# A change to a kernel

A Trainium2 kernel in raw Bass. Each change is traced through the code before it is run; then its result is given, and at the end why.

## The inputs

From the reference program:

~~~python
D_MODEL = 1024
BATCH = 1
SEQ = 256
DEPTH = 2
MOBA_HEAD_DIM = 128
MOBA_HEADS = D_MODEL // (2 * MOBA_HEAD_DIM)
MOBA_BLOCK = 256
MOBA_TOPK = 3
MOBA_QBLOCK = 32
GLA_DV = 128
GLA_HEADS = D_MODEL // (2 * GLA_DV)
GLA_DK = GLA_DV // 2
GLA_GATE_RANK = 16
GLA_GATE_NORM = 16.0
GLA_CHUNK = 64
GDN_DK = 128
GDN_DV = 128
GDN_HEADS = D_MODEL // GDN_DV
GDN_CONV = 4
GDN_CHUNK = 64
RPE_BUCKETS = 32
RPE_MAX_DIST = 2048
N_EXPERTS = 64
TOP_K = 6
N_GROUPS = 8
TOPK_GROUPS = 4
D_EXPERT = 256
D_SHARED = 256
ROUTED_SCALE = 2.5
MOE_BLOCK = 128
DEEPNORM_ALPHA = float((2 * DEPTH) ** 0.25)
DEEPNORM_BETA = float((8 * DEPTH) ** -0.25)
LN_EPS = 1e-5
NORM_EPS = 1e-6
N_EVEN = (DEPTH + 1) // 2
N_ODD = DEPTH // 2
MOBA_W = MOBA_HEADS * MOBA_HEAD_DIM
GLA_QK_W = GLA_HEADS * GLA_DK
GLA_V_W = GLA_HEADS * GLA_DV
EVEN_SPLITS = (MOBA_W, MOBA_W, MOBA_W, GLA_QK_W, GLA_QK_W, GLA_V_W, GLA_V_W, GLA_GATE_RANK)
EVEN_IN = sum(EVEN_SPLITS)
EVEN_MIX = MOBA_W + GLA_V_W
GRID_W = 64
def setup_inputs(seed=0):
    out = dict(first_inputs(seed))
    for name, value in second_inputs(seed + 1).items():
        if name != "x":
            out[name + "_2"] = value
    return out
def setup_inputs(seed=0):
    import zlib
    import numpy as np
    out = dict(_drawn_inputs(seed))
    spreads = {}
    factors = {'rpe_bias': 4.466,
     'ev_gk_w2': 4.68,
     'ev_gk_b': 8.0,
     'ev_norm': 8.0,
     'od_a_log': 3.877,
     'od_dt_bias': 3.18,
     'od_norm': 21.715,
     'ctx_2': 5.701,
     'b_mod_2': 5.454,
     'pool_scale_2': 5.573,
     'q_norm_g_2': 8.0,
     'k_norm_g_2': 8.0,
     'hy_conv_b_2': 8.0,
     'hy_b1_2': 8.0,
     'hy_b2_2': 5.433,
     'hy_freq_2': 8.0}
    for name, (base, spread) in spreads.items():
        noise = np.random.default_rng([zlib.crc32(name.encode()), seed]).standard_normal(out[name].shape)
        drawn = base * np.exp(spread * noise) if base else spread * noise
        out[name] = jnp.asarray(drawn.astype(out[name].dtype))
    for name, factor in factors.items():
        out[name] = (out[name] * factor).astype(out[name].dtype)
    return out
~~~

## The kernel

This version passes the check below. Parts that the changes do not touch are left out, as marked.

~~~python
import math
from contextlib import ExitStack
import numpy as np
import concourse.bass as bass
from concourse import mybir
F32 = mybir.dt.float32
ACT = mybir.ActivationFunctionType
ALU = mybir.AluOpType
AX = mybir.AxisListType
D = 1024
T = 256
NE = 64
ALPHA = float(4 ** 0.25)
FIXED = 4
TURN = "SS" + "QP" * 3 + "P" + "QP" * 6 + "Q"
BLOCKS = []
for kind in TURN:
    at = BLOCKS[-1][0] + BLOCKS[-1][1] if BLOCKS else 0
    BLOCKS.append((at, 4, 32) if kind == "Q" else (at, 2, 64))
# ... lines 20 to 22 left out
def shape_constants():
# ... lines 24 to 33 left out
    key = np.where(np.arange(NE) < FIXED, 1e6 - 1e5 * np.arange(NE), 63.0 - np.arange(NE))
    rank, rows, light = np.zeros(NE), np.zeros(NE), 0
    heavy = FIXED
    for kind, (p0, n, r) in zip(TURN, BLOCKS):
        for x in range(p0, p0 + n):
            rows[x] = r
            rank[x] = x if kind == "S" else 0
    for kind, (p0, n, r) in zip(TURN, BLOCKS):
        for x in range(p0, p0 + n):
# ... lines 43 to 45 left out
    for kind, (p0, n, r) in zip(TURN, BLOCKS):
        for x in range(p0, p0 + n):
            if kind == "Q":
                rank[x], light = light, light + 1
    blk["krow"] = np.broadcast_to(key, (128, NE))
    blk["rank"] = np.broadcast_to(rank, (128, NE))
    blk["rows"] = np.broadcast_to(rows, (128, NE))
    col = np.zeros((128, 2))
    col[0:NE, 0] = key
    col[0:NE, 1] = 128 * np.arange(NE)
# ... lines 56 to 128 left out
    at, cols, lo = {}, 0, 0
    for n in order:
        at[n] = (cols, blk[n].shape[1])
        cols += blk[n].shape[1]
        if n == first[-1]:
            lo = cols
# ... lines 135 to 147 left out
class Ticks:
# ... lines 149 to 160 left out
    def arrive(self, s, *key):
        self.n[s] = self.n.get(s, 0) + 16
        self.ev.table["landed", key] = (self.ev.sem(s), self.n[s])
        return self.ev.sem(s), 16
# ... lines 165 to 180 left out
        before = self.freed.get(b, ())
# ... lines 182 to 193 left out
        before = self.held.get(s)
# ... lines 195 to 198 left out
def build(nc, A, out, at, lo, tab_at):
    ctx = ExitStack()
    with ctx:
# ... lines 202 to 209 left out
        P, C, V, G, Q = (Ticks(ev, n) for n in ("pe", "act", "dve", "pool", "sp"))
        on = ev.at
# ... lines 212 to 230 left out
        order = sb("order", [1, 2, NE], mybir.dt.int32)
# ... lines 232 to 236 left out
        scr = nc.dram_tensor("scr_tab", [4, 512], F32, kind="Internal")
# ... lines 238 to 246 left out
        conv_w, colv, hyf = F("conv"), F("cols"), F("hyf")
# ... lines 248 to 286 left out
        def place(s):
            return wbuf[:, s, :] if s < 6 else (S(7, 2048), S(8, 2048), flat(wP[:, :, :]), S(1, 2048), S(2, 2048), misc,
                                                hma[:, 2, :], hma[:, 0, :], cst[:, lo:lo + 2048],
                                                cst[:, lo + 2048:lo + 4096])[s - 6]
        def unit(key, a, b):
            return place(slots.of.get(key, 0))[:, 0:a * b].rearrange("p (a b) -> p a b", b=b)
        def next_slot(e, key):
            s, before = slots.take(key)
            if before is not None:
                e.wait_ge(*on("used", before))
            return s
        def load(e, key, src):
            s = next_slot(e, key)
            e.dma_start(place(s)[:, 0:src.shape[1]], src).then_inc(*Q.arrive(f"w{s}", key))
# ... lines 301 to 303 left out
        def proj_f(e, key, n, rhs, freed_by, ready=None):
            u = unit(key, 8, n)
            p = fill_bank(e, key, freed_by)
            e.wait_ge(*on("landed", key))
# ... lines 308 to 315 left out
        def proj_t(e, key, n, lhs, freed_by, ready=None):
            u = unit(key, 8, n)
            p = fill_bank(e, key, freed_by)
            e.wait_ge(*on("landed", key))
# ... lines 320 to 329 left out
        def down(e, key, rhs, first, last):
            u = unit(key, 2, 1024)
            e.wait_ge(*on("landed", key))
            for kk in range(2):
                for j in range(8):
                    i = mm(e, Y(j), u[:, kk, j * 128:j * 128 + 128], rhs[kk], first and kk == 0 and j % 2 == 0,
                           last and kk == 1 and j % 2 == 1, True)
# ... lines 337 to 359 left out
        def out_pe(e, kind, src, ready, res, between=None, order=(0, 1, 2, 3)):
            take_y(e, ("y_res", res))
            for i, q in enumerate(order):
                if ready[q] is not None:
                    e.wait_ge(*on(*ready[q]))
                down(e, (kind, q), [src[:, 2 * q, :], src[:, 2 * q + 1, :]], i == 0, i == 3)
                if between is not None:
                    between(i)
        def out_rows_pe(e, kind, src, ready, res, between=None, order=(0, 1, 2, 3)):
            for i, q in enumerate(order):
# ... lines 370 to 374 left out
                for m in range(2):
                    for f in range(2):
                        for kk in range(2):
                            t = mm(e, YT(m, f), src[:, 2 * q + kk, m * 128:m * 128 + 128], u[:, kk, f * 512:f * 512 + 512],
                                   False, i == 3 and kk == 1, True)
# ... lines 380 to 390 left out
        def rows_pe(e, kind, cols, ready=None):
            for f in range(2):
# ... lines 393 to 395 left out
                for k in range(4):
                    j = 4 * f + k
                    t = mm(e, p[:, k * 128:k * 128 + 128], cols[:, j:j + 1].broadcast_to([128, 128]), ident, k == 0, k == 3,
# ... lines 399 to 407 left out
        def scale_dve(e, kind, q, res, rows):
            u = unit((kind, q), 2, 1024)
            e.wait_ge(*on("landed", (kind, q)))
# ... lines 411 to 425 left out
        def ada_steps(e, tasks):
            for n in tasks:
                c, total = TASKS[n][1], acc[:, n % 2, :]
                for k in range(8):
                    q, i = k // 2, k % 2
                    w = ada_at(n, q)[:, i * 1024:i * 1024 + 1024]
                    if i == 0:
                        e.wait_ge(*on("landed", ("ada", n, q)))
# ... lines 434 to 451 left out
        def ada_load(e, n, q, d, wait):
# ... lines 453 to 455 left out
            e.dma_start(ada_at(n, q), A["ada"][TASKS[n][0], q]).then_inc(*G.arrive(f"ada_w{(4 * n + q) % d}", ("ada", n, q)))
# ... lines 457 to 476 left out
        def ada_dve(e, n):
# ... lines 478 to 481 left out
            src, add = bank("ada_col", n)[:, 0:8], modb[:, r, :]
            if n not in WHOLE:
                src = bank("ada_col", n)[:, 256:512].rearrange("p (j t r) -> p j t r", j=2, t=4)[:, :, :, 0]
                dst, add = (x.rearrange("p (t j) -> p j t", j=2) for x in (dst, add))
            e.scalar_tensor_tensor(dst, src, one, add, ALU.add, ALU.add).then_inc(*V.up("mods", n))
# ... lines 487 to 493 left out
        def start_sp(e):
            e.dma_start(tab[:, :], A["table"]).then_inc(*Q.arrive("in_tab", "tab_in"))
            for n in range(2):
                for q in range(4):
                    e.dma_start(ada_at(n, q), A["ada"][n, q]).then_inc(*Q.arrive(f"in_a{4 * n + q}", ("ada", n, q)))
            e.dma_start(flat(xT[:, :, :]), A["xT"]).then_inc(*Q.arrive("in_x", "x"))
        def start_act(e):
            e.wait_ge(*on("landed", "tab_in"))
# ... lines 502 to 508 left out
        def start_dve(e):
# ... lines 510 to 513 left out
            e.wait_ge(*on("landed", "x"))
# ... lines 515 to 526 left out
        def rstd_act(e, kind, src, sq, eps, ready, rs, rs_free, between=None):
            for i in range(4):
                e.wait_ge(*on(*ready(i)))
                afn(e, sq[:, 2 * i:2 * i + 2, :], src[:, 2 * i:2 * i + 2, :], ACT.Square).then_inc(
# ... lines 531 to 583 left out
        def res_dve(e, kind, vi, l, hbase, hsec, f):
# ... lines 585 to 601 left out
            def turned(m):
                e.wait_ge(*on("n_t", kind, m, 0))
                for j in range(4):
                    o, p = slice(m * 128, m * 128 + 128), bank("n_t", kind, m, 0)[:, j * 128:j * 128 + 128]
# ... lines 606 to 676 left out
        def even_sp(e):
            for n, i in enumerate(E_ORDER):
                if n == 2:
                    e.dma_start(cst[:, 0:lo], A["consts"][:, 0:lo]).then_inc(*Q.arrive("in", "in"))
                load(e, ("e_proj", i), A["ev_glr"] if i == 12 else A["ev_in"][i])
            load_out(e, "e_out", A["ev_out"], E_OUT)
        def even_pool(e):
            e.wait_ge(*on("e_tabc"))
            e.dma_start(scr.ap(), rs_t[0:4, 0, :]).then_inc(*G.arrive("tab", "tab"))
            e.wait_ge(*on("landed", "tab"))
            for qt in range(2):
                src = bass.AP(scr, 128 * (1 - qt), [[1, 128], [512, 4], [1, 256]])
                e.dma_start(hank[:, qt, :, :], src).then_inc(*G.arrive("tab", "hank"))
        def even_pe(e):
# ... lines 691 to 694 left out
            def bias_pe():
                p = fill_bank(e, ("e_tab",), ("e_tabc",))
                e.wait_ge(*on("landed", "in"))
                mm(e, p[0:4, :], rpe33, K("hot")[0:33, :], True, True).then_inc(*P.up("e_tab"))
            def scores(h):
                for qt in range(2):
# ... lines 701 to 706 left out
                    if q == 0:
                        e.wait_ge(*on("landed", "hank"))
# ... lines 709 to 827 left out
        def even_act(e):
# ... lines 829 to 850 left out
            e.wait_ge(*on("landed", "in"))
# ... lines 852 to 870 left out
            rows_act(e, "r0", g_rows, (("landed", "tab"),))
# ... lines 872 to 883 left out
        def even_dve(e):
            def proj(i, dst, rows=128, cols=512, tokens=False):
                e.wait_ge(*on("e_proj", i))
                p = bank("e_proj", i)[0:rows, 0:cols]
# ... lines 888 to 1113 left out
        def by_row(v, q):
            p0, n, rows = BLOCKS[q]
            return v[:, :, p0:p0 + n].unsqueeze(3).broadcast_to([128, 2, n, rows])
        def of_block(v, q):
            return v.rearrange("p m (x r) -> p m x r", r=BLOCKS[q][2])
        def chosen_dve(e, l, q):
            p0, n, rows = BLOCKS[q]
            if q > 1:
                e.wait_ge(*on("m_xg", l, q - 2, 1))
            row = K("iota")[:, 0:rows].unsqueeze(1).unsqueeze(1).broadcast_to([128, 2, n, rows])
            e.tensor_tensor(of_block(m_G[q % 2], q), row, by_row(r_rk, q), ALU.is_equal).then_inc(*V.up("m_G", l, q))
        def shares_dve(e, l, q):
            if q > 1:
                e.wait_ge(*on("m_tt", l, q - 2))
            e.wait_ge(*on("m_G", l, q))
            e.tensor_tensor(of_block(m_PW[q % 2], q), of_block(m_G[q % 2], q), by_row(r_w, q), ALU.mult).then_inc(
                *V.up("m_PW", l, q))
        def gather_pe(e, l, q, half):
            p = fill_bank(e, ("m_xg", l, q, half), ("m_xl", l, q, half))
            e.wait_ge(*on("m_G", l, q))
            for kk in range(4):
                k = 4 * half + kk
                for m in range(2):
                    t = mm(e, p[:, kk * 128:kk * 128 + 128], n_tok[:, m, k * 128:k * 128 + 128], m_G[q % 2][:, m, :],
                           m == 0, m == 1)
            t.then_inc(*P.up("m_xg", l, q, half))
        def gather_act(e, l, q):
            e.wait_ge(*on("m_xg", l, q, 0))
            if q == 1:
                e.wait_ge(*on("m_shv", l, 1))
            for k in range(4):
                t = afn(e, m_xl[q % 2][:, k, :], bank("m_xg", l, q, 0)[:, k * 128:k * 128 + 128], ACT.Identity,
                        scale=comb[:, 2, k:k + 1], bias=comb[:, 3, k:k + 1])
            t.then_inc(*C.up("m_xl", l, q, 0))
        def gather_dve(e, l, q):
            e.wait_ge(*on("m_xg", l, q, 1))
            for k in range(4, 8):
                t = ts(e, m_xl[q % 2][:, k, :], bank("m_xg", l, q, 1)[:, (k - 4) * 128:(k - 4) * 128 + 128],
                       comb[:, 2, k:k + 1], comb[:, 3, k:k + 1], ALU.mult, ALU.add)
            t.then_inc(*V.up("m_xl", l, q, 1))
        def scatter_pe(e, l, q, m):
            for f in range(2):
                e.wait_ge(*on("m_ysc", l, q, f))
                t = mm(e, YT(m, f), m_tp[:, q % 2, 256 + m * 128:384 + m * 128], m_ys[:, q % 2, f * 512:f * 512 + 512],
                       False, q == NB - 1, True)
                if q == NB - 1:
                    t.then_inc(*P.up("y_out", f"m{l}", m, f))
            if m and q < NB - 1:
                t.then_inc(*P.up("m_y", l, q))
            elif m:
                P.also("m_y", l, q)
        def moe_sp(e, l, own, opening):
            out_of = [slots.ids[(slots.i + i) % NS] for i in range(NS)]
            opening = [(out_of[s[1]] if isinstance(s, tuple) else s, x) for s, x in opening]
            begin = [s for s, _ in own] + [s for s, _ in opening]
            cycle = [s for s, _ in own] + [13] + [s for s, _ in opening]
            slots.ids, slots.i = begin + cycle * 14, 0
            opens = dict([*own, *opening, (13, ("m_sh", l, 1, 1))])
            for s, x in opens.items():
                if x is not None:
                    slots.held.pop(s, None)
            def fill(key, src):
                s = next_slot(e, key)
                x = opens.pop(s, None)
                if x is not None:
                    e.wait_ge(*on(*x))
                e.dma_start(place(s)[:, 0:src.shape[1]], src).then_inc(*Q.arrive(f"w{s}", key))
            fill(("m_rt", l), A["router"][l])
            fill(("m_shg", l), A["sh_gu"][l, 0])
            fill(("m_shu", l), A["sh_gu"][l, 1])
            for q, (p0, n, rows) in enumerate(BLOCKS):
                if 0 <= q - SHARED_AT < 8:
                    j = q - SHARED_AT
                    if j > 1:
                        e.wait_ge(*on("m_shy", l, j - 2))
                    e.dma_start(flat(m_shd[j % 2]), A["sh_d"][l, j]).then_inc(*Q.arrive(f"shd{j % 2}", ("m_shd", l, j)))
                if p0 == FIXED:
                    e.wait_ge(*on("m_ord", l))
                rows_of = [bass.ds(0 if ev.dry else v, 128) for v in
                           ([128 * x for x in range(p0, p0 + n)] if p0 < FIXED else
                            [e.value_load(order[0:1, l, x:x + 1], min_val=0, max_val=128 * (NE - 1))
                             for x in range(p0, p0 + n)])]
# ... lines 1196 to 1202 stand in the diff
            p = fill_bank(e, ("m_cnt", l), ("m_key", l))
            e.wait_ge(*on("m_msk", l))
            for m in range(2):
                mm(e, p[0:64, 0:64], ones[:, 0:64], r_msk[:, m, :], m == 0, m == 1)
            for m in range(2):
                t = mm(e, p[0:64, 64:65], r_msk[:, m, :], ones[:, 0:1], m == 0, m == 1)
            t.then_inc(*P.up("m_cnt", l))
            p = fill_bank(e, ("m_rank", l), ("m_rT", l))
            mm(e, p[0:64, 0:128], r_msk[:, 0, :], K("before"), True, True)
            mm(e, p[0:64, 128:256], r_msk[:, 0, :], ones, True, False)
            mm(e, p[0:64, 128:256], r_msk[:, 1, :], K("before"), False, True)
            for m in range(2):
                t = tr(e, p[0:64, 256 + m * 128:384 + m * 128], r_msk[:, m, :])
            t.then_inc(*P.up("m_rank", l))
        def weights_pe(e, l):
            p = fill_bank(e, ("m_selt", l), ("m_sT", l))
            e.wait_ge(*on("m_selr", l))
            for m in range(2):
                t = tr(e, p[0:64, m * 128:m * 128 + 128], r_sel[:, m, :])
            t.then_inc(*P.up("m_selt", l))
        def order_pe(e, l):
            p = fill_bank(e, ("m_perm", l), ("m_tab", l))
            e.wait_ge(*on("m_pi", l))
            e.wait_ge(*on("m_rT", l))
            e.wait_ge(*on("m_sT", l))
            for m in range(2):
                mm(e, p[:, m * 64:m * 64 + 64], r_rT[:, m * 128:m * 128 + 128], r_pi, True, True)
            for m in range(2):
                mm(e, p[:, 128 + m * 64:192 + m * 64], r_sT[:, m * 128:m * 128 + 128], r_pi, True, True)
            mm(e, p[0:1, 256:320], K("kcol")[0:64, 1:2], r_pi, True, True).then_inc(*P.up("m_perm", l))
        def shared_pe(e, l, j):
            e.wait_ge(*on("m_shv", l, 1))
            e.wait_ge(*on("m_shs2", l, j))
            for m in range(2):
                for kk in range(2):
                    t = mm(e, YT(m, j // 4)[:, (j % 4) * 128:(j % 4) * 128 + 128], m_shh[:, kk, m * 128:m * 128 + 128],
                           m_shd[j % 2][:, kk, :], False, False, True)
            t.then_inc(*P.up("m_shy", l, j))
        def moe_pe(e, l, h):
            p = fill_bank(e, ("m_log", l), ("m_exp", l))
            u = unit(("m_rt", l), 8, 64)
            e.wait_ge(*on("landed", ("m_rt", l)))
            for m in range(2):
                for k in range(8):
                    if k % 4 == 0:
                        e.wait_ge(*on("n_h", h, m, k // 4))
                    t = mm(e, p[:, m * 64:m * 64 + 64], hT[:, k, m * 128:(m + 1) * 128], u[:, k, :], k == 0, k == 7)
            t.then_inc(*P.up("m_log", l))
            P.also("used", ("m_rt", l))
            def shared(m, half):
                key = (("m_shg", l), ("m_shu", l))[half]
                u = unit(key, 8, 256)
                e.wait_ge(*on("landed", key))
                for k in range(8):
                    t = mm(e, bank("m_sh", l, m)[:, half * 256:half * 256 + 256], u[:, k, m * 128:m * 128 + 128],
                           hT[:, k, :], k == 0, k == 7)
                t.then_inc(*P.up("m_sh", l, m, half))
                if m == 1:
                    P.also("used", key)
            fill_bank(e, ("m_sh", l, 0), ("m_shv", l, 0))
            shared(0, 0)
            shared(0, 1)
            ranks_pe(e, l)
            fill_bank(e, ("m_sh", l, 1), ("m_shv", l, 1))
            shared(1, 0)
            weights_pe(e, l)
            order_pe(e, l)
            shared(1, 1)
            take_yt(e, f"m{l}")
            for m in range(2):
                for f in range(2):
                    e.wait_ge(*on("n_x", h, m, f))
            gather_pe(e, l, 0, 0)
            add_x_pe(e)
            gather_pe(e, l, 0, 1)
            for q, (p0, n, rows) in enumerate(BLOCKS):
                es = range(p0, p0 + n)
                at = [slice(rows * i, rows * i + rows) for i in range(n)]
                p = fill_bank(e, ("m_gu", l, q), ("m_hh", l, q))
                e.wait_ge(*on("m_xl", l, q, 0))
                for k in range(8):
                    k0 = k // 4 * 4
                    if k == 4:
                        e.wait_ge(*on("m_xl", l, q, 1))
                    for i, x in enumerate(es):
                        u = unit(("m_w", l, x, k0), 4, 512)
                        if k == k0:
                            e.wait_ge(*on("landed", ("m_w", l, x, k0)))
                        t = mm(e, p[at[i], :], m_xl[q % 2][:, k, at[i]], u[:, k - k0, :], k == 0, k == 7, True)
                        if k % 4 == 3:
                            t.then_inc(*P.up("m_gu", l, q, k0, i))
                            P.also("used", ("m_w", l, x, k0))
                P.also("m_gu", l, q, 1)
                if q:
                    scatter_pe(e, l, q - 1, 0)
                if q + 1 < NB:
                    gather_pe(e, l, q + 1, 0)
                if q == 1:
                    p = fill_bank(e, ("m_topt", l), ("m_topr", l))
                    e.wait_ge(*on("m_top", l))
                    tr(e, p[0:1, 0:128], rt8[:, 0, 2, 0:1]).then_inc(*P.up("m_topt", l))
                if 0 <= q - SHARED_AT < 8:
                    shared_pe(e, l, q - SHARED_AT)
                p = fill_bank(e, ("m_tt", l, q), ("m_ttc", l, q))
                e.wait_ge(*on("m_PW", l, q))
                for m in range(2):
                    tr(e, p[:, 256 + m * 128:384 + m * 128], m_PW[q % 2][:, m, :])
                e.wait_ge(*on("m_hh", l, q))
                for i in range(2):
                    t = tr(e, p[:, i * 128:i * 128 + 128], m_hh[:, q % 2, i * 128:i * 128 + 128])
                t.then_inc(*P.up("m_tt", l, q))
                if q:
                    scatter_pe(e, l, q - 1, 1)
                if q + 1 < NB:
                    gather_pe(e, l, q + 1, 1)
                for half in range(2):
                    p = fill_bank(e, ("m_ys", l, q, half), ("m_ysc", l, q, half))
                    e.wait_ge(*on("m_ttc", l, q))
                    for kk in range(2):
                        for i, x in enumerate(es):
# ... lines 1323 to 1328 stand in the diff
                            if kk == 1:
                                t.then_inc(*P.up("m_ys", l, q, half, i))
                                if half == 1:
                                    P.also("used", key)
                    P.also("m_ys", l, q, half)
            for m in range(2):
                scatter_pe(e, l, NB - 1, m)
            over(e, l, over_pe, P)
        def moe_act(e, l):
            e.wait_ge(*on("m_log", l))
            afn(e, r_sc, pair(bank("m_log", l)[:, 0:128]), ACT.Exp, scale=-1.0).then_inc(*C.up("m_exp", l))
            for m in range(2):
                if m:
                    e.wait_ge(*on("m_rank", l))
                    afn(e, r_mT, bank("m_rank", l)[0:64, 256:512], ACT.Copy).then_inc(*C.up("m_mT", l))
                    e.wait_ge(*on("m_selt", l))
                    afn(e, r_sT, bank("m_selt", l)[0:64, 0:256], ACT.Copy).then_inc(*C.up("m_sT", l))
                e.wait_ge(*on("m_sh", l, m, 1))
                afn(e, m_sh[:, m, :], bank("m_sh", l, m)[:, 0:256], ACT.Silu).then_inc(*C.up("m_shs", l, m))
            gather_act(e, l, 0)
            for q in range(NB):
                e.wait_ge(*on("m_gu", l, q, 1))
                if q > 1:
                    e.wait_ge(*on("m_hh", l, q - 2))
                afn(e, m_sg[:, q % 2, :], bank("m_gu", l, q)[:, 0:256], ACT.Silu).then_inc(*C.up("m_sg", l, q))
                if q + 1 < NB:
                    gather_act(e, l, q + 1)
            over(e, l, over_act, C)
            e.preload_act_table_set(LN_EXP)
        def moe_dve(e, l):
            router_dve(e, l)
            def shared(m):
                e.wait_ge(*on("m_shs", l, m))
                e.tensor_tensor(m_shh[:, m, :], bank("m_sh", l, m)[:, 256:512], m_sh[:, m, :], ALU.mult).then_inc(
                    *V.up("m_shv", l, m))
            shared(0)
            order_dve(e, l)
            tables_dve(e, l)
            shares_dve(e, l, 0)
            chosen_dve(e, l, 1)
            shared(1)
            gather_dve(e, l, 0)
            past_dve(e, l)
            for q in range(NB):
                if 0 <= q - SHARED_AT < 8:
                    j = q - SHARED_AT
                    x = m_shd[j % 2]
                    e.wait_ge(*on("landed", ("m_shd", l, j)))
                    e.tensor_tensor(x, x, bc(g_rows[j // 4][:, (j % 4) * 128:(j % 4) * 128 + 128], 2), ALU.mult).then_inc(
                        *V.up("m_shs2", l, j))
                e.wait_ge(*on("m_sg", l, q))
                if q > 1:
                    e.wait_ge(*on("m_tt", l, q - 2))
                e.tensor_tensor(m_hh[:, q % 2, :], bank("m_gu", l, q)[:, 256:512], m_sg[:, q % 2, :],
                                ALU.mult).then_inc(*V.up("m_hh", l, q))
                if q == 1:
                    over_ranks_dve(e, l)
                if q + 2 < NB:
                    chosen_dve(e, l, q + 2)
                if q + 1 < NB:
                    shares_dve(e, l, q + 1)
                e.wait_ge(*on("m_tt", l, q))
                if q > 1:
                    e.wait_ge(*on("m_y", l, q - 2))
                e.tensor_copy(m_tp[:, q % 2, :], bank("m_tt", l, q)[:, :]).then_inc(*V.up("m_ttc", l, q))
                if q + 1 < NB:
                    gather_dve(e, l, q + 1)
                for f in range(2):
                    if q == 0:
                        e.wait_ge(*on("g_rowc", f"m{l}", f))
                    e.wait_ge(*on("m_ys", l, q, f))
                    e.tensor_tensor(m_ys[:, q % 2, f * 512:f * 512 + 512], bank("m_ys", l, q, f)[:, :], g_rows[f],
                                    ALU.mult).then_inc(*V.up("m_ysc", l, q, f))
            over(e, l, over_dve, V)
        o_wT = S(3, 2048)[0:64, 0:256]
        o_hid = S(0, 8, 256).rearrange("p (h m) n -> p h m n", m=2)
        o_hsg = S(1, 2, 256)
        o_wv = S(1, 8, 256)[:, 4:6, :]
        def over(e, l, body, who):
            L = f"m{l}"
# ... lines 1409 to 1412 left out
            with e.If_ne(flag, 0):
# ... lines 1414 to 1417 left out
                e.wait_ge(*on(L + "o_y", NE - 1))
                e.wait_ge(*on(L + "o_h", NE - 1, 1))
                e.wait_ge(*on(L + "o_w", NE - 1))
# ... lines 1421 to 1423 left out
        def over_sp(e, L, l):
            for x in range(NE):
                row = e.value_load(order[0:1, l, x:x + 1], min_val=0, max_val=128 * (NE - 1))
                if x > 1:
                    e.wait_ge(*on(L + "o_y", x - 2))
                for w in range(3):
                    src = A["moe_d"][l] if w == 2 else A["moe_gu"][l, w]
                    e.dma_start(wbuf[:, (x % 2) * 3 + w, :], src[bass.ds(0 if ev.dry else row, 128), :]).then_inc(*Q.arrive(f"{L}o_w{x % 2}", (L, "over", x)))
        def over_pe(e, L, l):
# ... lines 1433 to 1446 left out
            for x in range(NE + 1):
                if x < NE:
# ... lines 1449 to 1452 left out
                    e.wait_ge(*on("landed", (L, "over", x)))
                    for m in range(2):
# ... lines 1455 to 1457 left out
                        for half in range(2):
                            for k in range(8):
                                u = over_unit(x, k // 4)[:, k % 4, half * 256 + m * 128:half * 256 + m * 128 + 128]
                                t = mm(e, ps[n % 3][:, half * 256:half * 256 + 256], u, hT[:, k, :], k == 0, k == 7)
                        t.then_inc(*P.up(L + "o_g", x, m))
                if x:
# ... lines 1464 to 1466 left out
                    for kk in range(2):
                        for m in range(2):
                            for f in range(2):
                                t = mm(e, YT(m, f), o_hid[:, (x - 1) % 4, kk, m * 128:m * 128 + 128],
                                       u[:, kk, f * 512:f * 512 + 512], False, False, True)
                    t.then_inc(*P.up(L + "o_y", x - 1))
        def over_act(e, L, l):
            for x in range(NE):
# ... lines 1475 to 1484 left out
        def over_dve(e, L, l):
# ... lines 1486 to 1495 left out
            for x in range(NE):
                e.wait_ge(*on("landed", (L, "over", x)))
# ... lines 1498 to 1959 left out
        def rms_dve(e, kind, src, base, gi, dst, ready, mcols=None, u=None):
# ... lines 1961 to 1967 left out
            for i in range(4):
                o = u[:, 2 * i:2 * i + 2, :]
                e.wait_ge(*on(*ready(i)))
                e.tensor_tensor(o, src[:, 2 * i:2 * i + 2, :], bc(rs, 2), ALU.mult).then_inc(*V.up("n_n", kind, i))
# ... lines 1972 to 1986 left out
        def attn_sp(e):
# ... lines 1988 to 1990 left out
            e.dma_start(flat(a_cT), A["ctxT"]).then_inc(*Q.arrive("cx", "ctx"))
# ... lines 1992 to 1994 left out
        def attn_pool(e):
            e.wait_ge(*on("m_ys", 1, NB - 1, 1))
            e.dma_start(cst[:, lo:], A["consts"][:, lo:]).then_inc(*G.arrive("c2", "late"))
            e.wait_ge(*on("n_n", "m1", 0, 0))
            ada_pool(e, A_ADA[0:1])
            e.dma_start(y_w3, A["hy_w3_2"]).then_inc(*G.arrive("hw3", "w3"))
# ... lines 2001 to 2003 left out
        def attn_pe(e):
            rstd_pe(e, "ax", S(7, 8, 256))
            rstd_pe(e, "ac", S(6, 8, 256))
            def both(key, o):
                u, src = unit(key, 8, 256), (a_hc, hT)[o]
                p = fill_bank(e, key + (o,), (key[0] + "c", o))
                e.wait_ge(*on("landed", key))
                if o == 0:
                    e.wait_ge(*on("n_h", "ac", 7))
                for m in range(2):
                    for k in range(8):
                        a1, a2 = (u[:, k, m * 128:m * 128 + 128], src[:, k, :]) if key[0] == "a_k" else \
                            (src[:, k, m * 128:m * 128 + 128], u[:, k, :])
# ... lines 2017 to 2067 left out
            e.wait_ge(*on("landed", "late"))
# ... lines 2069 to 2121 left out
        def attn_act(e):
            rstd_act(e, "ax", xT, S(7, 8, 256), eps6, lambda i: ("n_x", "m1", 1, i // 2), rs_t[:, 0, 0:256], None)
            rstd_act(e, "ac", a_cT, S(6, 8, 256), eps6, lambda i: ("landed", "ctx"), rs_t[:, 1, 0:256], None)
# ... lines 2125 to 2186 left out
        def attn_dve(e):
            rms_dve(e, "ax", xT, 12, 8, hT, lambda i: ("n_x", "m1", 1, i // 2))
            rms_dve(e, "ac", a_cT, 12, 8, a_hc, lambda i: ("landed", "ctx"), modc, a_cT)
# ... lines 2190 to 2366 left out
        def hyena_sp(e):
# ... lines 2368 to 2371 left out
            for i in range(4):
                e.wait_ge(*on("o_u", i // 2, i % 2))
                e.dma_start(out[:, 512 * i:512 * i + 512], o_tok[:, i // 2, (i % 2) * 512:(i % 2) * 512 + 512]).then_inc(
                    *Q.arrive("out", "out", i))
            e.wait_ge(*on("landed", "out", 3))
# ... lines 2377 to 2383 left out
        def filt_pe(e, n):
            m, q, o, hf = Y_FILT[n]
            p = fill_bank(e, ("y_filt", n), ("y_fd", n))
            if n == 0:
                e.wait_ge(*on("y_hd", 1))
                e.wait_ge(*on("landed", "w3"))
# ... lines 2390 to 2405 left out
        def spectrum_dve(e, n):
            q, c = Y_SPEC[n]
            o = slice(c * 512, c * 512 + 512)
# ... lines 2409 to 2417 left out
        def hyena_pe(e):
# ... lines 2419 to 2448 left out
            def rows_and_weights():
# ... lines 2450 to 2457 left out
                e.wait_ge(*on("landed", ("y_fn",)))
# ... lines 2459 to 2655 left out
        def pool_program(e):
            start_pool(e)
            e.wait_ge(*on("landed", ("ada", 1, 3)))
# ... lines 2659 to 2726 left out
def small_table(v):
# ... lines 2728 to 2743 left out
    cols, n = [], 0
    for name, a in (("hcw", v["hy_conv_w_2"][0]), ("hcb", v["hy_conv_b_2"][0]), ("skip", v["hy_skip_2"][0]),
# ... lines 2746 to 2748 left out
        cols.append(by_column(a))
        n += cols[-1].shape[1]
    put("cols", np.concatenate(cols, 1))
# ... lines 2752 to 2815 left out
~~~

## The check

Each version is built for the chip and then run in the instruction-level simulator with its race detector on. The run must end, and the outputs must be finite and agree with the reference within bounds. A version can fail by a data race, a semaphore race, a deadlock, NaN or inf, wrong values, a read of memory that it has not written, or a refusal by the build. The simulator fills memory that was never written with NaN and refuses most reads of bytes that still belong to an earlier tile. The race detector takes semaphore waits and drains, with what follows from them, as order. Queue order serves between TensorE's matmuls and transposes, except in the row-tile case below; on another engine it does not order a compute instruction's write after an earlier compute instruction's read, whatever the distance. It also counts as data races, when nothing orders them, two engines on one PSUM bank and 32-partition quadrant, reads included; two matmuls from different row tiles of one tiling mode into one bank and quadrant; and two Pool instructions in which different Q7 cores both read or both write the same 16 partitions, the cores being counted from each operand's start partition. A wait on an engine's compute instruction covers its earlier compute instructions. Most reads of SBUF or PSUM bytes last written under another tensor's name are refused, padding included.

## Change 1, to the kernel above

~~~diff
--- before.py
+++ after.py
@@ -1196,7 +1196,16 @@
                 for part in (0, 4, "d"):
                     for x in range(n):
                         src = A["moe_d"][l] if part == "d" else A["moe_gu"][l, part // 4]
-                        fill(("m_w", l, p0 + x, part), src[rows_of[x], :])
+                        key = ("m_w", l, p0 + x, part)
+                        if part == "d" and p0 + x == NE - 1:
+                            s = next_slot(e, key)
+                            for f in range(2):
+                                cols = slice(f * 512, f * 512 + 512)
+                                e.dma_start(place(s).rearrange("p (k n) -> p k n", k=2)[:, :, cols],
+                                            src[rows_of[x], :].rearrange("p (k n) -> p k n", k=2)[:, :, cols]).then_inc(
+                                                *Q.arrive(f"w{s}", (*key, f) if f == 0 else key))
+                        else:
+                            fill(key, src[rows_of[x], :])
             slots.ids, slots.i = list(range(NS)), 0
             over(e, l, over_sp, Q)
         def ranks_pe(e, l):
@@ -1323,6 +1332,8 @@
                             key = ("m_w", l, x, "d")
                             u = unit(key, 2, 1024)
                             if half == 0 and kk == 0:
+                                e.wait_ge(*on("landed", (*key, 0) if x == NE - 1 else key))
+                            if half == 1 and kk == 0 and x == NE - 1:
                                 e.wait_ge(*on("landed", key))
                             t = mm(e, p[at[i], :], m_tp[:, q % 2, kk * 128 + rows * i:kk * 128 + rows * i + rows],
                                    u[:, kk, half * 512:half * 512 + 512], kk == 0, kk == 1, True)
~~~

### Trace

1. Inventory.
 - Hunk 1, `moe_sp`: for part `"d"` of expert 63 (`p0 + x == NE - 1`) the single `fill` becomes `next_slot` plus two DMAs on the SP queue. Each moves 512 columns of both `k` halves into `place(s)`. Both increment `w{s}` by 16, under keys `(*key, 0)` and `key`. Every other `"m_w"` load still goes through `fill(key, ...)` with the same arguments.
 - Hunk 2, `moe_pe`: at `half == 0 and kk == 0` the wait for expert 63 becomes `landed (*key, 0)`. A new wait on `landed key` stands at `half == 1 and kk == 0`. The PSUM banks, `m_tp` and the matmul operands are unchanged.

2. Which block takes the new path. `TURN` is SS, QP three times, P, QP six times, Q. Experts: 4 + 18 + 2 + 36 + 4 = 64. Blocks: 2 + 6 + 1 + 12 + 1 = 22. The last block is a Q with `p0 = 60, n = 4, rows = 32`. Block 0 (p0 = 0, n = 2) and a middle block such as block 8, the lone P (p0 = 22, n = 2), never meet `p0 + x == 63`. In block 21 the load loop meets it once, at part `"d"`, x = 3. This happens once per layer `l`.

3. Shapes. `unit(key, 2, 1024)` reads 2048 columns of `place(s)`, so the row holds k = 2 by n = 1024. The new views are `"p (k n) -> p k n", k=2` on both sides, sliced to `[128, 2, 512]`. For f = 0 they cover columns 0:512 and 1024:1536; for f = 1 they cover 512:1024 and 1536:2048. The partitions stay in dim 0 and the last dim is contiguous. The union is the whole row, with no element named twice. Is the consumer's half the same as the producer's? The matmul reads `u[:, kk, half * 512:half * 512 + 512]`, so half 0 takes exactly the bytes of f = 0 for both kk. The mapping is right.

4. Does leaving `fill` lose a wait? `fill` also pops `opens` and waits on the opening event of a slot. A layer makes 3 + 192 = 195 loads, and this one is the last. The slot order is `begin + cycle * 14`, with every `own`, 13 and `opening` slot in each cycle, so each slot with an opening entry has been filled many times by then. Its entry is gone, and `next_slot` still performs `e.wait_ge(*on("used", before))`. Nothing is lost in that respect.

5. Keys. `arrive(self, s, *key)` stores `table["landed", key]` with `(self.ev.sem(s), self.n[s])`. The call `Q.arrive(f"w{s}", (*key, f) if f == 0 else key)` passes one tuple in each case. The consumer's `on("landed", (*key, 0) if x == NE - 1 else key)` passes the same tuple form. The names agree, the `x` in `moe_pe` is the expert number from `es = range(p0, p0 + n)`, and `slots.of` receives `key` through `next_slot`, so `unit(key, ...)` finds the slot.

6. Semaphore values. Let N be `n["w{s}"]` before this load. The first DMA records N + 16 under `(*key, 0)`, and the second records N + 32 under `key`. Has every increment up to N already arrived? `next_slot` waits for the previous tenant's `used` event, and that tenant's matmuls waited for its own `landed` value N. The semaphore therefore stands at N when the first new DMA is issued.

7. Are the two new DMAs ordered with each other? The loop issues f = 0 and then f = 1 on SP with no wait between. Both are in flight on one semaphore. The PE wait at half 0 is `w{s} >= N + 16`. The Trainium skill, in its DMA page, says that completion is not FIFO per issuing engine, and that when two DMAs in flight share one semaphore a threshold for the earlier one can be passed by engine completions of the later one. Here up to 16 SDMA engines each post +1 per DMA. Some engines can finish their f = 1 part while another has not finished its f = 0 part, and the sum reaches N + 16. In whole-DMA terms, the f = 1 increment alone also lifts the semaphore from N to N + 16. Different increments can meet this wait.

8. Could another wait close it? The PE waits before that matmul are `m_ysc` through `fill_bank`, `m_ttc` for block 21, and `landed` of experts 60 to 62's `"d"` loads. Those three loads come through `fill` on earlier turns of the slot cycle and say nothing about which of the two new DMAs landed. The new `landed key` wait, at N + 32, comes after the half 0 matmuls, so it arrives too late. The question stays open and becomes a failure.

9. Is such an intermediate wait already part of the passing version? In `over_sp` three DMAs share `o_w{x % 2}`, but all use the key `(L, "over", x)`; `arrive` overwrites it, so only the last value is waited for. `hank` has two DMAs under one key, again waited at the total. The `out` stores wait only on the fourth. The `in_a{4 * n + q}` loads have one semaphore each. In `even_pool`, `tab` is waited for before the `hank` DMAs are issued on the same semaphore. For these sharers, none of those waits asks for a partial total while a later DMA is in flight. The new code has a different structure.

10. Remaining places. The half 1 wait needs N + 32, which only both complete DMAs give, and it precedes the first expert 63 matmul of half 1. The half 1, kk = 1 matmul follows on the same queue. `P.also("used", key)` stays at the end of half 1, after both halves are read, so reuse of the slot is guarded. In `over_sp` the direct writes to `wbuf` use other semaphores, and the guards at the start of `over` are left out. No cycle forms: both DMAs depend only on `used` of the slot's previous tenant, as the old one did, and neither depends on the matmuls that wait for them.

11. Weighing. Data placement, keys and total counts are consistent, and nothing suggests a build refusal. The fault is the wait for N + 16 with two unordered DMAs incrementing the same `w{s}`. The ambiguity exists on any schedule, since the program has nothing between the two issues. A data race on the 512-column half (matmul reading bytes f = 0 may not yet have written) is the consequence of the same flaw, and wrong values would need unlucky timing. The forecast is a semaphore race on `w{s}`, first met in layer 0, block 21, expert 63.

Verdict before the run: it fails with a semaphore race (chance of passing: 8 in 100).

### Result

The version failed with a semaphore race.

~~~text
SemaphoreRace: PE (I-16240) waits for semaphore $126 w13 >= 192, which can be met by SP (I-1517) (incremented it to 192) and also by SP (I-1522) (incremented it to 208): on hardware the wait may pass after either.
~~~

## Trying a fix

Step 7 found it. With N = 176, the PE wait for `w13` >= 192 belongs to `(*key, 0)`; SP I-1517 and I-1522 are the two unordered halves, reaching 192 and 208. The first half needs a semaphore that the second does not increment.

~~~diff
--- before.py
+++ after.py
@@ -1204,5 +1204,5 @@
                                 e.dma_start(place(s).rearrange("p (k n) -> p k n", k=2)[:, :, cols],
                                             src[rows_of[x], :].rearrange("p (k n) -> p k n", k=2)[:, :, cols]).then_inc(
-                                                *Q.arrive(f"w{s}", (*key, f) if f == 0 else key))
+                                                *Q.arrive("w_half" if f == 0 else f"w{s}", (*key, f) if f == 0 else key))
                         else:
                             fill(key, src[rows_of[x], :])
~~~

Half 0 will wait only on `w_half`, half 1 on `w{s}` at N + 16, and PE passes both before `used`. Layer 1 reaches its `w_half` load behind `used` waits that follow layer 0's PE wait, so 16 and 32 stay distinct. The new risks are one more semaphore in a crowded kernel and left-out bookkeeping in `ev.sem`. Both look small, and the column halves already match their readers. Chance of passing: 88 in 100.

The patched version passed the check.

The pass confirms that the separate `w_half` cures the semaphore race in the simulator; the patched version was not run on a chip. Each half's wait now counts one DMA alone, and both the split and the overlap of the two DMAs stay. It gives up one more semaphore. The forecast about layer 1 leans on left-out slot code; the pass bears it out. The printed lines show no other place to mend.

## Why change 1 failed

The deciding rule is the one that step 7 takes from the Trainium skill's DMA page: completion is not FIFO per issuing engine, and two DMAs in flight on one semaphore can pass the earlier one's threshold early. Before the change, the single `fill` put one DMA on the slot's semaphore between waits.

A chip could be harmed too: the half 0 matmul could read weight columns that have not landed. No chip run shows it.

The trace in hindsight. The forecast was right, and by the real cause. Step 7 decided it.

Step 8 is false in "come through `fill` on earlier turns of the slot cycle": the `"d"` loads of experts 60 to 62 are the three fills directly before this load. Its conclusion holds, since their landing says nothing about the two new DMAs.

Step 9 leaves out one user of `tab`: `even_act` passes `("landed", "tab")` to `rows_act`, whose body is left out. A wait there for the first 16 could stand while the `hank` DMAs are in flight. It would still be safe, because `even_pool` issues them after its own wait for `tab`, so their increments are ordered after the ones counted.

Steps 4 and 6 lean on the left-out slot code. The pass of the patched version settles in the simulator that the split views, the tuple keys and the bypassed `fill` are sound. The message names no layer, but its count fits step 11's "layer 0": 176 on w13 means eleven earlier loads of that slot. `place` has 16 slots, so 195 loads in a layer use slot 13 at least eleven times before the last load, and in layer 1 the same load would start from about twice that value.

To carry over. When several DMAs increment one semaphore and a consumer waits for only part of the total, check that each increment the wait does not count is ordered after the wait, or after the increments it does count. If neither holds, give the part its own semaphore or add the order. A wait for the full total of that semaphore does not have this fault.
